# A change to a kernel

A Trainium2 kernel in raw Bass. Each change is traced through the code before it is run; then its result is given, and at the end why.

## The inputs

From the reference program:

~~~python
D_MODEL = 1024
BATCH = 1
SEQ = 512
DEPTH = 1
CHUNK = 64
N_PREV_CHUNKS = 8
BAND_CHUNKS = N_PREV_CHUNKS + 1
N_HEADS = 16
HEAD_DIM = 64
D_ATTN = N_HEADS * HEAD_DIM
D_CONV = D_MODEL
CONV_WIDTH = 3
MAX_REL = 256
D_FF = 4 * D_MODEL
N_BRANCHES = 2
EPS = 1e-6
NEG_INF = -1e30
DEPTH_2 = 2
F32 = jnp.float32
N_MIXERS = 4
GRID_W = 64
MEM_LEN = 256
NORM_EPS = 1e-6
ATT_HEADS = 16
ATT_KV_HEADS = 4
ATT_HEAD_DIM = D_MODEL // ATT_HEADS
ATT_Q_W = ATT_HEADS * ATT_HEAD_DIM
ATT_KV_W = ATT_KV_HEADS * ATT_HEAD_DIM
ROPE_THETA = 10000.0
WINDOW = 128
ATT_BLOCK = 128
NA_ROWS_MAX = 8
NA_COLS = 16
NA_QCOLS = 16
NA_KCOLS = NA_QCOLS + NA_COLS
X_HEADS = 4
X_HEAD_DIM = 128
X_W = X_HEADS * X_HEAD_DIM
HG_KEY_DIM = 128
HG_HEADS = D_MODEL // HG_KEY_DIM
HG_VAL_DIM = D_MODEL // HG_HEADS
HG_W = HG_HEADS * HG_KEY_DIM
HG_CHUNK = 16
SSM_INNER = 2 * D_MODEL
SSM_HEAD_DIM = 64
SSM_HEADS = SSM_INNER // SSM_HEAD_DIM
SSM_GROUPS = 8
SSM_HEADS_PER_GROUP = SSM_HEADS // SSM_GROUPS
def setup_inputs(seed=0):
    out = dict(first_inputs(seed))
    for name, value in second_inputs(seed + 1).items():
        if name != "x":
            out[name + "_2"] = value
    return out
def setup_inputs(seed=0):
    import zlib
    import numpy as np
    out = dict(_drawn_inputs(seed))
    spreads = {}
    factors = {'q_norm_g': 8.0,
     'k_norm_g': 8.0,
     'conv_b': 4.901,
     'b_gate': 8.0,
     'mem_norm_g_2': 4.602,
     'a_sink_2': 8.0,
     'b_lb_logits_2': 60.632,
     'ffn_conv_b_2': 4.283,
     'b_norm_g_2': 8.0}
    for name, (base, spread) in spreads.items():
        noise = np.random.default_rng([zlib.crc32(name.encode()), seed]).standard_normal(out[name].shape)
        drawn = base * np.exp(spread * noise) if base else spread * noise
        out[name] = jnp.asarray(drawn.astype(out[name].dtype))
    for name, factor in factors.items():
        out[name] = (out[name] * factor).astype(out[name].dtype)
    return out
~~~

## The kernel

This version passes the check below. Parts that the changes do not touch are left out, as marked.

~~~python
import itertools
from contextlib import ExitStack
import numpy as np
import concourse.bass as bass
from concourse import mybir
F32 = mybir.dt.float32
F32R = mybir.dt.float32r
ALU = mybir.AluOpType
ACT = mybir.ActivationFunctionType
P = 128
T = 512
D = 1024
DT = D // P
# ... lines 14 to 20 stand in the diff
HEADS, HEAD_DIM, CHUNK, MAX_REL = 16, 64, 64, 256
FF1 = 4 * D
HALF = FF1 // P // 2
# ... lines 24 to 26 left out
MEM = 256
KV_HEADS = 4
X_HEADS = 4
FF2 = 2816 // P
HG_HEADS, HG_CHUNK = 8, 16
CHUNKS = T // HG_CHUNK
BLOCK_CHUNKS = P // HG_CHUNK
LEAD = {"qkv", "up0", "memkv", "a_in", "a_out", "ffn_in0", "b_in", "b_out", "ffn_in1"}
# ... lines 35 to 40 left out
PARAM_COLS = {}
# ... lines 42 to 47 left out
    PARAM_COLS[_name] = _at
    _at += _n
PARAM_W = _at
# ... lines 51 to 58 left out
MASK_COLS = {}
# ... lines 60 to 63 left out
MASK_W = _at
class Stage:
    def __init__(self, name, cbs, kt, first_slot, first_cb, prev):
        self.name, self.cbs, self.kt = name, cbs, kt
# ... lines 68 to 79 left out
class Order:
    def __init__(self, eng, own):
        self.eng, self.own, self.count, self.last = eng, own, {}, None
    def wait(self):
        if self.last is not None:
            self.eng.wait_ge(*self.last)
    def __call__(self, ins, sem=None):
        sem = self.own if sem is None else sem
        ins.then_inc(sem, 1)
        self.count[sem] = self.count.get(sem, 0) + 1
        self.last = (sem, self.count[sem])
# ... lines 91 to 95 left out
        self.first, self.tiles, self.second = first, tiles, second
# ... lines 97 to 100 left out
    def __init__(self, q, k, width, bias, scale, sink, v, out_part, out_cols, last, dst, heads_bias=None):
        self.q, self.k, self.width, self.bias, self.scale, self.sink = q, k, width, bias, scale, sink
        self.v, self.out_part, self.out_cols, self.last, self.dst = v, out_part, out_cols, last, dst
        self.heads_bias = heads_bias
def build(nc, stream, x_in, mem_in, consts_in, rope_in, params_in, masks_in, ext_in, out):
    stages = {}
    slot = cb = 0
    prev = None
    for name, cbs, kt in STAGES:
# ... lines 110 to 115 left out
    with ExitStack() as ctx:
        def sem(name):
            return ctx.enter_context(nc.semaphore(name))
        KB = 1024
# ... lines 120 to 125 left out
        x_res = sb("x_res", [DT, T], 48 * KB)
        h_hi = sb("h_hi", [DT, T], 64 * KB, F32R)
        h_lo = sb("h_lo", [DT, T], 80 * KB, F32R)
        consts = sb("consts", [CONST_W], 96 * KB)
        at = 96 * KB + -(-4 * CONST_W // 32) * 32
        masks = sb("masks", [MASK_W], at, mybir.dt.uint8)
        at += -(-MASK_W // 32) * 32
        params = sb("params", [PARAM_W], at)
        at += -(-4 * PARAM_W // 32) * 32
        small = {}
# ... lines 136 to 150 left out
        def ar(name, shape, kb, dtype=F32):
            return sb(name, shape, arena + int(kb * KB), dtype)
        square = ar("square", [2, T], 70)
        rms = ar("rms", [T], 74)
# ... lines 155 to 158 left out
        o_all = ar("o_all", [DT, T], 0)
        o_lo1 = ar("o_lo1", [DT, T], 0, F32R)
        o_hi1 = ar("o_hi1", [DT, T], 32, F32R)
        y_conv = ar("y_conv", [DT, T], 48)
        y_lo = ar("y_lo", [DT, T], 48, F32R)
        y_hi = ar("y_hi", [DT, T], 16, F32R)
# ... lines 165 to 172 left out
        mem = ar("mem", [DT, MEM], 80)
        mem_k = [ar(f"mem_k{i}", [X_HEADS, MEM], 80 + 8 * i) for i in range(2)]
        mem_v = [ar(f"mem_v{i}", [MEM // P, X_HEADS * P], 84 + 8 * i) for i in range(2)]
        o2 = ar("o2", [12, T], 0)
        o_lo2 = ar("o_lo2", [12, T], 0, F32R)
        o_hi2 = ar("o_hi2", [12, T], 24, F32R)
        o_hi3 = Joined(ar("o_hi_x", [X_HEADS, T], 24, F32R), X_HEADS, sb("o_hi_heads", [HG_HEADS, T], 80 * KB, F32R))
        q_win = ar("q_win", [DT, T], 24)
        k_win = ar("k_win", [2, T], 40)
        v_win = ar("v_win", [BLOCKS, KV_HEADS * HEAD_DIM], 44)
        xq = ar("xq", [X_HEADS, T], 48)
        probs2 = ar("probs2", [P_BUFS, T], 56)
        probs2_t = ar("probs2_t", [2, T], 68)
        y_all = sb("y_all", [DT, T], 64 * KB)
# ... lines 187 to 193 stand in the diff
            ar(n, [T], 46 + 2 * i) for i, n in enumerate(
                ["hg_key_f", "hg_key_b", "hg_qd_f", "hg_qd_b", "hg_grow_f", "hg_grow_b", "hg_qb_f", "hg_qb_b"])]
        hg_s_f, hg_s_b, hg_ke_f, hg_ke_b = [ar(n, [BLOCKS, P], 62 + 2 * i) for i, n in enumerate(
# ... lines 197 to 201 left out
        hg_state_f = ar("hg_state_f", [BLOCKS - 1, P], 90)
        hg_state_b = ar("hg_state_b", [BLOCKS - 1, P], 92)
# ... lines 204 to 208 left out
        def param(name, i=0):
            c = PARAM_COLS[name]
            return params[:, c + i:c + i + 1]
        acc = [ctx.enter_context(nc.psum_tensor(f"acc{i}", [P, T], F32)) for i in range(BANKS)]
        ps_s = [ctx.enter_context(nc.psum_tensor(f"ps_s{i}", [P, T], F32)) for i in range(2)]
# ... lines 214 to 220 stand in the diff
        mem_loaded = sem("mem_loaded")
        loaded = [sem(f"loaded{i}") for i in range(RING)]
# ... lines 223 to 229 left out
        dve_own = sem("dve_own")
        setup_done = sem("setup_done")
        setup_act = sem("setup_act")
        h_ready = sem("h_ready")
        o_ready = sem("o_ready")
        y_ready = sem("y_ready")
# ... lines 236 to 256 left out
        pn_ready = sem("pn_ready")
        pt_made = sem("pt_made")
# ... lines 259 to 264 stand in the diff
        rope_ready = sem("rope_ready")
        gelu_ready = sem("gelu_ready")
# ... lines 267 to 285 left out
        for pair in range(HEADS // 2):
            for t, parity in itertools.product(range(BLOCKS), range(2)):
                h, off = 2 * pair + parity, HEAD_DIM * parity
                cols, last = slice(t * P, (t + 1) * P), parity == 1 and t == BLOCKS - 1
# ... lines 290 to 297 left out
                units_win.append(Unit(
                    q=q_win[off:off + HEAD_DIM, pair, cols], k=k_win[off:off + HEAD_DIM, kv // 2, lo * P:hi * P],
                    width=(hi - lo) * P, bias=consts[:, m:m + (hi - lo) * P], scale=1.0, sink=(param("sink", h), small["neg_sink"][:, h:h + 1]),
                    v=[v_win[:, b, kv * HEAD_DIM:(kv + 1) * HEAD_DIM] for b in range(lo, hi)],
                    out_part=off, out_cols=(t * P, (t + 1) * P), last=last, dst=o2[:, pair, :]))
        for layer in range(2):
            for h in range(X_HEADS):
                for t in range(BLOCKS):
                    units_x[layer].append(Unit(
                        q=xq[:, h, t * P:(t + 1) * P], k=mem_k[layer][:, h, :], width=MEM, bias=small["zero"][:].to_broadcast([P, MEM]),
                        scale=float(P) ** -0.5, sink=None, v=[mem_v[layer][:, b, h * P:(h + 1) * P] for b in range(MEM // P)],
                        out_part=0, out_cols=(t * P, (t + 1) * P), last=t == BLOCKS - 1,
                        dst=o2[:, h + (0 if layer else DT), :]))
        CONV_TILES = stages["conv"].cbs * DT // len(units1)
        conv_turn = lambda c: ((c + 1) * DT - 1) // CONV_TILES + 1
        XQ_FIRST, XQ_TILES = 13, 3
        xq_turn = lambda c: ((c - XQ_FIRST + 1) * DT - 1) // XQ_TILES + 1
# ... lines 315 to 322 stand in the diff
        HEAD_TILES = [0, 8, 16, 26, 36, 40]
        b_in_turn = lambda j: ((j + 1) * DT - 1) // B_IN_TILES
        block = ctx.enter_context(nc.Block())
# ... lines 326 to 334 stand in the diff
            for s in range(2, RING):
                sp.dma_start(w_raw[:, s, :], stream[s]).then_inc(loaded[s], 16)
            sp.dma_start(masks_f32[:], masks_in).then_inc(masks_loaded, 16)
            with sp.Fori(1, n_slots // RING, 1) as it:
                for s in range(RING):
                    sp.wait_ge(slot_done, it * RING + (s + 1 - RING))
                    sp.dma_start(w_raw[:, s, :], stream[bass.ds(it * RING + s, 1)].rearrange("a p n -> p (a n)"))\
                        .then_inc(loaded[s], 16)
            for i in range(0, DT, 2):
                sp.wait_ge(x_ready, 3 * DT + i + 2)
                sp.dma_start(out[:, i:i + 2, :], x_res[:, i:i + 2, :]).then_inc(stored, 16)
            sp.wait_ge(stored, 16 * DT // 2)
        @block.gpsimd
        def _(pool):
            def split(slot):
                s = slot % RING
                pool.wait_ge(loaded[s], 16 * (slot // RING + 1))
                raw = w_raw[:, s, :]
                hi = w_hi[:, s, :, :].rearrange("p t n -> p (t n)")
                lo = w_lo[:, s, :, :].rearrange("p t n -> p (t n)")
                nc.gpsimd.tensor_copy(hi, raw).then_inc(hi_made, 1)
                pool.wait_ge(hi_made, slot + 1)
                nc.gpsimd.tensor_tensor(lo, raw, f32(hi), ALU.subtract).then_inc(split_made, 1)
            nc.gpsimd.memset(small["zero"][:], 0.0).then_inc(zero_made, 1)
            pool.wait_ge(zero_made, 1)
            for slot in range(n_slots):
                split(slot)
        def lagged(cbs, first, upto):
            plan, nxt = {}, 0
            for c in range(first, cbs + 1):
                n_ = min(upto - nxt, upto if c == cbs else min(2, c - nxt))
                plan[c] = list(range(nxt, nxt + n_))
                nxt += n_
# ... lines 368 to 375 stand in the diff
                t_free[:] = [(sem_, value)]
            def three_passes(st, ps, s, t, x_hi, x_lo, k, cols):
# ... lines 378 to 383 left out
            def bank_free(st, c):
                if c < BANKS:
                    if st.prev is not None:
                        pe.wait_ge(st.prev.free, st.prev.cbs - BANKS + c + 1)
                else:
                    pe.wait_ge(st.free, c - (BANKS - 1))
# ... lines 390 to 414 left out
            def block_tiles(st, first, end, x_hi, x_lo, cols=T):
                for tile in range(first, end):
                    c, k = divmod(tile, st.kt)
                    if k == 0:
                        bank_free(st, c)
                    if tile % SLOT_TILES == 0:
                        pe.wait_ge(split_made, st.first_slot + tile // SLOT_TILES + 1)
                    three_passes(st, acc[st.bank(c)][:, 0:cols], (st.first_slot + tile // SLOT_TILES) % RING,
                                 tile % SLOT_TILES, x_hi, x_lo, k, cols)
# ... lines 424 to 433 left out
            def waits_for(sem_, first):
                return lambda k: pe.wait_ge(sem_, first + k + 1)
            def sum_square(i, tiles, ones, cols=T, sq=square):
# ... lines 437 to 439 left out
                pe.wait_ge(sq_ready, n["sq"] + 1)
                nc.tensor.matmul(ps_t[:, 0:cols], ones, sq[:, n["sq"] % sq.shape[1], 0:cols],
                                 start=(i == 0), stop=(i == tiles - 1)).then_inc(sq_used, 1)
# ... lines 443 to 458 left out
            def attention(units, p, p_t, also):
                u0 = n["unit"]
                def scores(j):
# ... lines 462 to 464 left out
                    if u0 + 2 * j >= 2:
                        pe.wait_ge(s_used, u0 + 2 * j)
                    blocks = pair[0].width // P
                    for b in range(blocks):
                        cols = slice(b * P, (b + 1) * P)
                        for i, u in enumerate(pair):
# ... lines 471 to 473 left out
                def turn(i):
                    u = units[i]
                    take_t(pt_ready, u0 + i + 1)
                    pe.wait_ge(pn_ready, u0 + i + 1)
                    src = p[:, (u0 + i) % P_BUFS, :]
                    for b in range(u.width // P):
                        mm = nc.tensor.transpose(ps_t[:, b * P:(b + 1) * P], src[:, b * P:(b + 1) * P], const("ident"))
# ... lines 481 to 488 stand in the diff
                    for b, i in order if rows < P else sorted(order, key=lambda at: at[1]):
                        u = pair[i]
                        mm = nc.tensor.matmul(ps_o[u.out_part:u.out_part + rows, u.out_cols[0]:u.out_cols[1]], u.v[b],
                                              p_t[:, (u0 + 2 * j + i) % 2, b * P:(b + 1) * P],
                                              start=(b == 0), stop=(b == blocks - 1))
# ... lines 494 to 500 stand in the diff
                    scores(j + LOOK)
                    if j:
                        weigh(j - 1)
                    for i in (2 * j, 2 * j + 1):
                        turn(i)
                        for work in also.get(i, []):
                            work()
                weigh(len(units) // 2 - 1)
                n["unit"] += len(units)
# ... lines 510 to 514 left out
            lead(st, h_hi, h_lo, waits_for(h_ready, 0), first_norm)
# ... lines 516 to 531 left out
            for c in range(st.cbs):
                if c % 2 == 0:
                    products(st, c, o_hi1, o_lo1, ready=waits_for(o_ready, 0) if c == 0 else None)
                else:
                    products(st, c, y_hi, y_lo, ready=waits_for(y_ready, 0) if c == 1 else None)
            looped(stages["out"], 4, h_hi, h_lo, ready=waits_for(m_ready, 0))
            for half in range(2):
                looped(stages[f"up{half}"], 4, h_hi, h_lo, ready=waits_for(h_ready, n["h"]),
# ... lines 540 to 542 left out
            def post_norm():
                n["rms"] += 1
                n["y"] += 1
                take_t(rms_ready, n["rms"])
                pe.wait_ge(y_sq_used, DT * n["y"])
                for b in range(BLOCKS):
# ... lines 549 to 555 stand in the diff
            def conv_mlp(layer):
                looped(stages[f"ffn_in{layer}"], 4, h_hi, h_lo, ready=waits_for(h_ready, n["h"]), then=input_norm)
                n["h"] += DT
                st = stages[f"ffn_out{layer}"]
                for c in range(st.cbs):
# ... lines 561 to 565 left out
            def mixer_out(st, x_hi):
                for c in range(BANKS, st.cbs):
# ... lines 568 to 570 left out
            lead(st, h_hi, h_lo, waits_for(h_ready, n["h"]), input_norm)
# ... lines 572 to 580 left out
            mem_st = stages["memkv"]
            def mem_sums():
                for i in range(DT):
                    sum_square(i, DT, const("ones"), MEM, mem)
            def mem_lead(k):
                pe.wait_ge(h_ready, 3 * DT + k + 1)
                lead_step(mem_st, k, h_hi, h_lo, MEM)
            also = {i: [] for i in range(len(units_win) + len(units_x[0]))}
            first_xq, end_xq = XQ_FIRST * DT, st.cbs * DT
            for i, a in enumerate(range(first_xq, end_xq, XQ_TILES)):
                also[i].append(lambda a=a: block_tiles(st, a, min(a + XQ_TILES, end_xq), h_hi, h_lo))
            also[MEM_SUMS].append(mem_sums)
            for k in range(DT):
                also[MEM_LEAD[k]].append(lambda k=k: mem_lead(k))
# ... lines 595 to 603 stand in the diff
            also[X_FIRST - 2 * LOOK - 1].append(mem_ready)
            out_st = stages["a_out"]
            def out_lead(k):
                pe.wait_ge(o_ready, DT + k + 1)
                lead_step(out_st, k, o_hi2, o_lo2)
            for k, turn_ in enumerate(A_OUT_TURNS):
                also[X_FIRST + turn_].append(lambda k=k: out_lead(k))
            n["h"] += DT
            attention(units_win + units_x[0], probs2, probs2_t, also)
# ... lines 613 to 615 left out
            mixer_out(st, o_hi2)
            conv_mlp(0)
            st = stages["b_in"]
            lead(st, h_hi, h_lo, waits_for(h_ready, n["h"]), input_norm)
            n["h"] += DT
            def head_in(h, j):
                if h < HG_HEADS:
                    first = (X_HEADS + 5 * h) * DT
# ... lines 624 to 627 left out
            def out_lead(k):
                pe.wait_ge(o_ready, DT + 12 + k + 1)
                lead_step(stages["b_out"], k, o_hi3, o_lo2)
            first = X_HEADS * DT
            block_tiles(st, first, first + B_IN_TILES, h_hi, h_lo)
            pe.wait_ge(st.free, X_HEADS)
# ... lines 634 to 636 left out
            def head_scores(h, part):
# ... lines 638 to 655 left out
                if part == 0:
                    if h:
                        pe.wait_ge(hg_chain, h)
                    else:
                        pe.wait_ge(s_used, n["unit"])
# ... lines 661 to 663 left out
                else:
                    pe.wait_ge(hg_s, 3 * h + part)
# ... lines 666 to 673 left out
            def head_keys(h, d):
                take_t(hg_ke, 2 * h + d + 1)
                for b in range(BLOCKS):
                    mm = nc.tensor.transpose(ps_t[:, b * P:(b + 1) * P], hg_block_k[d][:, b * P:(b + 1) * P], const("ident"))
                mm.then_inc(hg_ket, 1)
            def head_updates(h, d):
# ... lines 680 to 683 left out
                for b in range(BLOCKS - 1):
                    src = b + d
                    mm = nc.tensor.matmul(bank[:, b * P:(b + 1) * P], [hg_ke_f, hg_ke_b][d][:, src, :], hg_v[:, src, :],
                                          start=True, stop=True)
# ... lines 688 to 694 stand in the diff
                    if b:
                        parts.append((hg_state_f[:, b - 1, :], hg_qb_f[:, cols]))
                    if b < BLOCKS - 1:
                        parts.append((hg_state_b[:, b, :], hg_qb_b[:, cols]))
                    for i, (left, right) in enumerate(parts):
                        mm = nc.tensor.matmul(ps_o[:, cols], left, right, start=(i == 0), stop=(i == len(parts) - 1))
# ... lines 701 to 735 left out
        def _(act):
            n = {"sq": 0, "y": 0, "rms": 0, "unit": 0}
            def squared(src, cols=T, sq=square):
                bufs = sq.shape[1]
                if n["sq"] >= bufs:
                    act.wait_ge(sq_used, n["sq"] - bufs + 1)
                nc.scalar.activation(sq[:, n["sq"] % bufs, 0:cols], src, ACT.Square).then_inc(sq_ready, 1)
                n["sq"] += 1
            def post_norm(st, sq=square):
                for i in range(DT):
                    if i < 2:
                        act.wait_ge(sq_used, n["sq"])
# ... lines 748 to 755 left out
                    nc.scalar.activation(sq[:, i % 2, :], src, ACT.Square).then_inc(y_sq, 1)
                n["y"] += 1
                root(n["y"], 1.0 / D, small["eps_d"][:], BLOCKS, summed=y_sum)
            def root(sums, scale, eps, cols=T, dst=rms, summed=sq_used):
                act.wait_ge(summed, sums)
                if n["rms"]:
                    act.wait_ge(rms_used, n["rms"])
                nc.scalar.activation(dst[:, 0:cols], ps_t[:, 0:cols], ACT.Sqrt, scale=scale, bias=eps).then_inc(rms_ready, 1)
                n["rms"] += 1
            def norm(src, sem_, first, cols=T, sq=square):
                for i in range(DT):
                    act.wait_ge(sem_, first + i + 1)
                    squared(src[:, i, 0:cols], cols, sq)
                root(n["sq"], 1.0 / D, small["eps_d"][:], cols)
            def attention(units, p, p_t, also):
                u0 = n["unit"]
                def exps(i):
# ... lines 773 to 775 left out
                    act.wait_ge(s_used, u0 + i + 1)
                    nc.scalar.activation(p[:, b, 0:u.width], p[:, b, 0:u.width], ACT.Exp, scale=-1.0,
                                         bias=small["neg_max"][:, b:b + 1],
                                         accum_out=small["row_sum"][:, b:b + 1]).then_inc(p_ready, 1)
                    if u.sink is not None:
                        nc.scalar.activation(small["sink_exp"][:, b:b + 1], u.sink[0], ACT.Exp,
                                             bias=small["neg_max"][:, b:b + 1]).then_inc(sink_ready, 1)
# ... lines 783 to 785 left out
                def take(i):
                    u, b = units[i], (u0 + i) % 2
                    act.wait_ge(pt_made, u0 + i + 1)
                    if u0 + i >= 2:
                        act.wait_ge(pv_done, u0 + i // 2 * 2)
                    nc.scalar.activation(p_t[:, b, 0:u.width], ps_t[:, 0:u.width], ACT.Copy).then_inc(pt_ready, 1)
                def load_bias(i):
                    if i >= len(units) or units[i].heads_bias is None or not units[i].heads_bias[1]:
                        return
                    h = units[i].heads_bias[0]
                    if h >= 2:
                        act.wait_ge(s_used, u0 + i - i % 2)
                    act.dma_start(toeplitz[:, h % 2, :], ext_in[h]).then_inc(bias_in[h % 2], 16)
                for i in range(2):
# ... lines 800 to 816 stand in the diff
                if c < 2 * DT:
                    act.wait_ge(st.free, c + 1)
                    squared(qk[:, c, :])
                if c:
                    root(DT + c, 1.0, small["eps_q"][:])
            act.wait_ge(setup_done, 2)
            nc.scalar.activation(small["lb_exp"][:], small["lb_exp"][:], ACT.Exp).then_inc(setup_act, 1)
            attention(units1, probs, probs_t, {})
            for c in range(2 * DT):
                act.wait_ge(stages["gate"].free, c + 1)
                nc.scalar.activation(gates[:, c, :], gates[:, c, :], ACT.Tanh, scale=0.5,
                                     bias=small["half_gate_b"][:, c:c + 1]).then_inc(gate_ready, 1)
            norm(x_res, stages["out"].free, 0)
            act.dma_start(mem[:], mem_in).then_inc(mem_loaded, 16)
            act.wait_ge(y_ready, DT)
# ... lines 832 to 842 left out
            also = {MEM_INPUT + 1 + i // 2: lambda i=i: mem_squares([i, i + 1]) for i in range(0, DT, 2)}
# ... lines 844 to 853 left out
            def head_act(h, j, func, done):
                if 0 <= h < HG_HEADS:
                    act.wait_ge(st.free, X_HEADS + 5 * h + j + 1)
# ... lines 857 to 868 left out
            def head_keys(h, d):
# ... lines 870 to 872 left out
                nc.scalar.activation([hg_ke_f, hg_ke_b][d][:].rearrange("p b n -> p (b n)"), ps_t[:], ACT.Copy).then_inc(hg_ke, 1)
            head_in(0)
            for h in range(HG_HEADS):
# ... lines 876 to 884 left out
                for d, way in enumerate("fb"):
                    act.wait_ge(hg_rest, 2 * h + d + 1)
                    end, near, rest = (end_f, end_b)[d][:, 1:CHUNKS + 1], (near_f, near_b)[d][:], hg_in[h % 2][:, 2 + d, :]
# ... lines 888 to 893 left out
                nc.scalar.activation(hg_v[:].rearrange("p b n -> p (b n)"), ps_t[:], ACT.Copy).then_inc(v_ready, 1)
# ... lines 895 to 902 left out
            norm(x_res, x_ready, 2 * DT)
            gelus(1)
            post_norm(stages["ffn_out1"], sq=ffn_tmp)
# ... lines 906 to 912 stand in the diff
                    step(nc.vector.tensor_copy(hi, src))
                    step.wait()
                    step(nc.vector.tensor_tensor(lo, src, f32(hi), ALU.subtract), sem_)
                else:
                    step(nc.vector.tensor_scalar(hi, src, gain, None, ALU.mult))
                    step.wait()
                    step(nc.vector.scalar_tensor_tensor(lo, src, gain, f32(hi), ALU.mult, ALU.subtract), sem_)
            def invert_rms(dst, src=rms, cols=T):
                n["rms"] += 1
                dve.wait_ge(rms_ready, n["rms"])
                step.wait()
                step(nc.vector.reciprocal(dst[:, 0:cols], src[:, 0:cols]), rms_used)
            def layer_input(src, gain, cols=T, tiles=range(DT)):
                for i in tiles:
                    split(src[:, i, 0:cols], h_hi[:, i, 0:cols], h_lo[:, i, 0:cols], h_ready, gain(i))
# ... lines 928 to 980 left out
            def attention(units, p, also):
                u0 = n["unit"]
                def top(i):
                    u, b = units[i], (u0 + i) % P_BUFS
                    dve.wait_ge(s_ready, u0 + i + 1)
# ... lines 986 to 989 left out
                    if u0 + i >= P_BUFS:
                        dve.wait_ge(pt_made, u0 + i - P_BUFS + 1)
                    step(nc.vector.tensor_tensor_reduce(p[:, b, 0:u.width], ps_s[(u0 + i) % 2][:, 0:u.width], u.bias, -u.scale,
                                                        3e38 if u.sink is None else u.sink[1], ALU.add, ALU.min,
                                                        small["neg_max"][:, b:b + 1]), s_used)
                def scales(j):
                    if 2 * j >= len(units):
                        return
                    b = (u0 + 2 * j) % P_BUFS
                    total, inverse = small["row_sum"][:, b:b + 2], small["inv_sum"][:, b:b + 2]
                    dve.wait_ge(p_ready, u0 + 2 * j + 2)
                    if units[2 * j].sink is not None:
                        n["sink"] += 2
                        dve.wait_ge(sink_ready, n["sink"])
                        step(nc.vector.tensor_tensor(total, total, small["sink_exp"][:, b:b + 2], ALU.add))
                        step.wait()
                    step(nc.vector.reciprocal(inverse, total))
                    step.wait()
# ... lines 1008 to 1019 stand in the diff
                        top(2 * j + 1)
                step.wait()
                for j in range(LOOK):
                    tops(j)
                scales(0)
                for j in range(len(units) // 2):
                    tops(j + LOOK)
# ... lines 1027 to 1065 stand in the diff
            for c in range(st.cbs):
                if c < 2 * DT:
# ... lines 1068 to 1070 left out
                for i in plan.get(c, []):
                    invert_rms(rstd)
                    step.wait()
                    step(nc.vector.scalar_tensor_tensor(qk[:, i, :], qk[:, i, :], param("q_g") if i < DT else
# ... lines 1075 to 1080 stand in the diff
                step.wait()
                step(nc.vector.tensor_tensor(low, ex(d, 0), ex(d, 1), ALU.add))
# ... lines 1083 to 1085 left out
                step(nc.vector.tensor_tensor(low, ex(d, 1), one, ALU.mult))
                step.wait()
                step(nc.vector.tensor_scalar(one, low, -1.0, 1.0, ALU.mult, ALU.add))
            conv_st = stages["conv"]
            def conv(c):
                i, part = divmod(c, 3)
                t_, u = ffn_tmp[:, 0, :], ffn_tmp[:, 1, :]
                scaled(conv_st, c, t_ if part == 0 else u)
                step.wait()
                if part == 1:
                    w = [param("conv_w", 8 * k + i) for k in range(3)]
                    step(nc.vector.tensor_tensor(u, u, t_, ALU.mult))
                    step.wait()
                    step(nc.vector.tensor_scalar(t_, u, w[2], param("conv_b", i), ALU.mult, ALU.add))
                    step.wait()
                    step(nc.vector.scalar_tensor_tensor(t_[:, 1:T], u[:, 0:T - 1], w[1], t_[:, 1:T], ALU.mult, ALU.add))
                    step.wait()
                    step(nc.vector.scalar_tensor_tensor(t_[:, 2:T], u[:, 0:T - 2], w[0], t_[:, 2:T], ALU.mult, ALU.add))
                elif part == 2:
                    step(nc.vector.tensor_tensor(y_conv[:, i, :], u, t_, ALU.mult))
            also = {i: [] for i in range(len(units1) + 1)}
            for c in range(conv_st.cbs):
                also[conv_turn(c)].append(lambda c=c: conv(c))
# ... lines 1109 to 1119 stand in the diff
            for i in range(DT):
                for b in range(2):
# ... lines 1122 to 1124 left out
                    step(nc.vector.scalar_tensor_tensor(g, g, 1.0, acc[st.bank(2 * i + b)][:], ALU.add, ALU.mult), st.free)
                step.wait()
                step(nc.vector.tensor_tensor(gates[:, i, :], gates[:, i, :], gates[:, DT + i, :], ALU.add))
                split(gates[:, i, :], h_hi[:, i, :], h_lo[:, i, :], m_ready)
            st = stages["out"]
            for i in range(DT):
                dve.wait_ge(slot_done, st.made(i))
                step.wait()
                step(nc.vector.scalar_tensor_tensor(x_res[:, i, :], acc[st.bank(i)][:], 0.5, x_res[:, i, :], ALU.mult, ALU.add),
# ... lines 1134 to 1151 left out
            def conv_mlp(layer, next_gain):
                invert_rms(rstd_in)
                st = stages[f"ffn_in{layer}"]
                def conv(i):
# ... lines 1156 to 1163 left out
                    step(nc.vector.scalar_tensor_tensor(t_[:, 0:T - 1], g[:, 1:T], w[2], t_[:, 0:T - 1], ALU.mult, ALU.add),
                         conv_ready)
                def hidden(i):
# ... lines 1167 to 1170 left out
                    step(nc.vector.tensor_tensor(t_, up, t_, ALU.mult))
                    split(t_, hid_hi[:, i, :], hid_lo[:, i, :], hid_ready)
# ... lines 1173 to 1175 left out
                take_y(stages[f"ffn_out{layer}"], ffn_tmp)
                add_norm(lambda i: param("norm_g", 32 * layer + 24 + i), next_gain)
# ... lines 1178 to 1184 stand in the diff
            st = stages["a_in"]
            plan = lagged(XQ_FIRST, BANKS, 10)
            for c in range(XQ_FIRST):
# ... lines 1188 to 1194 left out
                for i in plan.get(c, []):
                    dst = q_win[:, i, :] if i < DT else k_win[:, i - DT, :]
# ... lines 1197 to 1207 left out
            mem_st = stages["memkv"]
            def mem_block(c):
# ... lines 1210 to 1212 left out
                else:
                    feat_v(mem_st, c, normed, MEM)
# ... lines 1215 to 1218 left out
            also = {i: [] for i in range(len(units_win) + len(units_x[0]))}
            for c in range(XQ_FIRST, st.cbs):
                also[xq_turn(c)].append(lambda c=c: scaled(st, c, xq[:, c - 12, :]))
            also[MEM_INPUT].append(lambda: dve.wait_ge(mem_loaded, 16))
            for i in range(DT):
                also[MEM_INPUT + i // 2].append(lambda i=i: layer_input(mem, lambda i: param("mem_g", i), MEM, [i]))
            also[MEM_SUMS + 1].append(lambda: invert_rms(rstd_in, cols=MEM))
            for c in range(mem_st.cbs):
# ... lines 1227 to 1238 stand in the diff
            st = stages["b_in"]
            for j in range(X_HEADS):
                scaled(st, j, xq[:, j, :])
            def head_in(h, j):
                if h < HG_HEADS:
                    scaled(st, X_HEADS + 5 * h + j, hg_in[h % 2][:, j, :])
                else:
                    for i in [(4, 5), (), (6, 7), (8, 9), (10,)][j]:
                        split_out(i, o_hi3)
            attention(units_x[1], probs2, {b_in_turn(j): [lambda j=j: head_in(0, j)] for j in range(5)})
            for s_ in (hg_s_f, hg_s_b):
                step.wait()
                step(nc.vector.memset(s_[:], 0.0))
            by_chunk = lambda ap: ap.rearrange("p (c t) -> p c t", t=HG_CHUNK)
            key, qd, grow, qb = (hg_key_f, hg_key_b), (hg_qd_f, hg_qd_b), (hg_grow_f, hg_grow_b), (hg_qb_f, hg_qb_b)
            small_of = lambda name, d: small[name + "_" + "fb"[d]]
# ... lines 1255 to 1259 left out
            def head_decays(h):
# ... lines 1261 to 1276 left out
                for d in range(2):
                    b_, end, near = hg_in[h % 2][:, 2 + d, :], (end_f, end_b)[d], (near_f, near_b)[d]
# ... lines 1279 to 1302 left out
            def head_levels(h):
                def decayed(dst, src, d, side, level, half, done=None):
                    by = near_of(d, side, level)
                    if half is None:
                        src, dst, by = by_chunk(src), by_chunk(dst), by.unsqueeze(2).to_broadcast([P, CHUNKS, HG_CHUNK])
                    else:
# ... lines 1309 to 1311 left out
                        dst = pick(dst) if side else dst.rearrange("p (s c t) -> p s c t", c=m, t=HG_CHUNK)
# ... lines 1313 to 1333 left out
            def head_scores(h, part):
                dve.wait_ge(hg_st, 3 * h + part + 1)
                into = [hg_s_f, hg_s_b]
                def keep(d, level, bank, at, done=None):
                    m = MASK_COLS["fb"[d] + str(level)]
                    mask = masks[:, m:m + (P if level == 0 else P // 2)]
                    if level == 0:
                        dst = into[d][:]
# ... lines 1342 to 1344 left out
                    else:
                        half = HG_CHUNK << (level - 1)
                        spans = P // half // 2
                        dst = into[d][:].rearrange("p b (s x t) -> p b s x t", x=2, t=half)[:, :, :, 1 - d, :]
# ... lines 1349 to 1364 left out
            def head_states(h):
                for d, state in enumerate([hg_state_f, hg_state_b]):
# ... lines 1367 to 1369 left out
                    for i in range(BLOCKS - 1):
                        b = BLOCKS - 2 - i if d else i
                        done = hg_chain if d and i == BLOCKS - 2 else None
# ... lines 1373 to 1375 left out
                        else:
                            over = b + d
                            step(nc.vector.scalar_tensor_tensor(state[:, b, :], state[:, b + 2 * d - 1, :], blk[:, over:over + 1],
                                                                u_[:, b, :], ALU.mult, ALU.add), done)
            def head_out(h):
                invert_rms(rstd_head, ffn_tmp[:, 1, :])
                step.wait()
                step(nc.vector.scalar_tensor_tensor(o2[:, X_HEADS + h, :], ps_o[:], param("b_norm_g", h), rstd_head[:], ALU.mult, ALU.mult),
                     o_taken)
# ... lines 1385 to 1390 stand in the diff
                    head_in(h + 1, 0)
                if h:
# ... lines 1393 to 1401 left out
                head_scores(h, 0)
                head_in(h + 1, 3)
# ... lines 1404 to 1410 stand in the diff
            head_out(HG_HEADS - 1)
            split_out(X_HEADS + HG_HEADS - 1, o_hi3)
# ... lines 1413 to 1423 left out
def shape_constants():
# ... lines 1425 to 1443 left out
    masks = np.concatenate([keep[c] for c in MASK_COLS], 1).astype(np.float32)
# ... lines 1445 to 1448 left out
def layout(a):
# ... lines 1450 to 1470 left out
    tiles = np.concatenate([np.asarray(o).reshape(-1, P, P) for o in order])
    at = 0
    for name, cbs, kt in STAGES:
# ... lines 1474 to 1479 left out
    params = np.concatenate([
# ... lines 1481 to 1486 left out
    consts, rope, masks = shape_constants()
# ... lines 1488 to 1499 left out
~~~

## The check

Each version is built for the chip and then run in the instruction-level simulator with its race detector on. The run must end, and the outputs must be finite and agree with the reference within bounds. A version can fail by a data race, a semaphore race, a deadlock, NaN or inf, wrong values, a read of memory that it has not written, or a refusal by the build. The simulator fills memory that was never written with NaN and refuses most reads of bytes that still belong to an earlier tile.

## Change 1, to the kernel above

~~~diff
--- before.py
+++ after.py
@@ -14,7 +14,7 @@
 BLOCKS = T // P
 EPS = 1e-6
 NEG = -1e30
-X_PARTS = 4
+X_CUTS = [0, 1, 2, 4, 6, 8]
 RING = 6
 SLOT_TILES = 8
 BANKS = 4
@@ -187,7 +187,7 @@
         hid_hi = ar("hid_hi", [FF2, T], 0, F32R)
         hid_lo = ar("hid_lo", [FF2, T], 44, F32R)
         hid_tmp = ar("hid_tmp", [FF2, T], 44)
-        masks_f32 = ar("masks_f32", [MASK_W], 0)
+        masks_f32 = ar("masks_f32", [MASK_W], 92)
         hg_in = [ar(f"hg_in{i}", [5, T], 24 + 10 * i) for i in range(2)]
         hg_v = ar("hg_v", [BLOCKS, P], 44)
         (hg_key_f, hg_key_b, hg_qd_f, hg_qd_b, hg_grow_f, hg_grow_b, hg_qb_f, hg_qb_b) = [
@@ -214,7 +214,7 @@
         ps_t = ctx.enter_context(nc.psum_tensor("ps_t", [P, T], F32))
         ps_o = ctx.enter_context(nc.psum_tensor("ps_o", [P, T], F32))
         params_loaded = sem("params_loaded")
-        x_loaded = [sem(f"x_loaded{i}") for i in range(X_PARTS)]
+        x_loaded = [sem(f"x_loaded{i}") for i in range(len(X_CUTS) - 1)]
         small_in = sem("small_in")
         masks_loaded = sem("masks_loaded")
         rope_loaded = sem("rope_loaded")
@@ -259,6 +259,7 @@
         pt_ready = sem("pt_ready")
         pv_done = sem("pv_done")
         o_taken = sem("o_taken")
+        o_copied = sem("o_copied")
         gate_ready = sem("gate_ready")
         conv_ready = sem("conv_ready")
         qk_ready = sem("qk_ready")
@@ -315,8 +316,9 @@
         MEM_INPUT = xq_turn(stages["a_in"].cbs - 1)
         MEM_SUMS = MEM_INPUT + DT // 2 + 1
         MEM_LEAD = [MEM_INPUT + 1 + k for k in range(4)] + [MEM_SUMS, MEM_SUMS, MEM_SUMS + 1, MEM_SUMS + 2]
-        MEM_FIRST, MEM_TILES = MEM_LEAD[-1] + 2, 3
-        mem_turn = lambda c: MEM_FIRST + ((c - BANKS + 1) * DT - 1) // MEM_TILES + 1
+        MEM_FIRST, MEM_UNITS = MEM_LEAD[-1] + 2, 38
+        mem_cut = [(stages["memkv"].cbs - BANKS) * DT * i // MEM_UNITS for i in range(MEM_UNITS + 1)]
+        mem_turn = lambda c: MEM_FIRST + next(i for i in range(MEM_UNITS) if mem_cut[i + 1] >= (c - BANKS + 1) * DT) + 1
         A_OUT_TURNS = [2, 3, 4, 5, 6, 7, 8, 9, 10, 12, 15]
         X_FIRST = len(units_win)
         B_IN_TILES = 3
@@ -326,9 +328,7 @@
         @block.sync
         def _(sp):
             sp.dma_start(w_raw[:, 0, :], stream[0]).then_inc(loaded[0], 16)
-            sp.dma_start(params[:], params_in).then_inc(params_loaded, 16)
-            for i in range(X_PARTS):
-                part = slice(i * DT // X_PARTS, (i + 1) * DT // X_PARTS)
+            for i, part in enumerate(map(slice, X_CUTS[:-1], X_CUTS[1:])):
                 sp.dma_start(x_res[:, part, :], x_in[:, part, :]).then_inc(x_loaded[i], 16)
             sp.dma_start(w_raw[:, 1, :], stream[1]).then_inc(loaded[1], 16)
             sp.dma_start(consts[:], consts_in).then_inc(small_in, 16)
@@ -368,8 +368,13 @@
             return plan
         @block.tensor
         def _(pe):
-            n = {"sq": 0, "y": 0, "rms": 0, "v": 0, "unit": 0, "o": 0, "h": 0}
+            n = {"sq": 0, "y": 0, "rms": 0, "v": 0, "unit": 0, "o": 0, "copied": 0, "h": 0}
             t_free = []
+            def out_free():
+                if n["copied"]:
+                    pe.wait_ge(o_copied, n["copied"])
+                if n["o"]:
+                    pe.wait_ge(o_taken, n["o"])
             def take_t(sem_, value):
                 if t_free:
                     pe.wait_ge(*t_free[0])
@@ -481,8 +486,7 @@
                     mm.then_inc(pt_made, 1)
                 def weigh(j):
                     pair = units[2 * j:2 * j + 2]
-                    if n["o"]:
-                        pe.wait_ge(o_taken, n["o"])
+                    out_free()
                     pe.wait_ge(pt_ready, u0 + 2 * j + 2)
                     blocks, rows = pair[0].width // P, pair[0].v[0].shape[1]
                     order = [(b, i) for b in range(blocks) for i in range(2)]
@@ -494,7 +498,7 @@
                         if b == blocks - 1:
                             mm.then_inc(pv_done, 1)
                     if pair[1].last:
-                        n["o"] += 1
+                        n["copied"] += 1
                 for j in range(LOOK):
                     scores(j)
                 for j in range(len(units) // 2):
@@ -549,7 +553,7 @@
                     mm = nc.tensor.matmul(ps_t[:, b:b + 1], rstd_in[:, b * P:(b + 1) * P], const("ones")[:, 0:1],
                                           start=True, stop=True)
                 mm.then_inc(y_sum, 1)
-                pe.wait_ge(o_taken, n["o"])
+                out_free()
                 pe.wait_ge(y_diag, n["y"])
                 nc.tensor.matmul(ps_o[:], const("ones"), normed[:, 1, :], start=True, stop=True).then_inc(y_rstd, 1)
                 n["o"] += 1
@@ -595,9 +599,9 @@
             for c in range(BANKS, mem_st.cbs):
                 if c % 8 >= 4:
                     also[mem_turn(c) + 1].append(lambda c=c: transpose_v(mem_st, c, normed[:, c % 2, :], MEM // P))
-            for i in range((mem_st.cbs - BANKS) * DT // MEM_TILES):
-                first = BANKS * DT + MEM_TILES * i
-                also[MEM_FIRST + i].append(lambda first=first: block_tiles(mem_st, first, first + MEM_TILES, h_hi, h_lo, MEM))
+            for i in range(MEM_UNITS):
+                first, end = BANKS * DT + mem_cut[i], BANKS * DT + mem_cut[i + 1]
+                also[MEM_FIRST + i].append(lambda first=first, end=end: block_tiles(mem_st, first, end, h_hi, h_lo, MEM))
             def mem_ready():
                 pe.wait_ge(stages["a_in"].free, stages["a_in"].cbs)
                 pe.wait_ge(mem_st.free, mem_st.cbs)
@@ -688,7 +692,7 @@
                 mm.then_inc(hg_u, 1)
             def head_out(h):
                 pe.wait_ge(hg_chain, h + 1)
-                pe.wait_ge(o_taken, n["o"])
+                out_free()
                 for b in range(BLOCKS):
                     cols = slice(b * P, (b + 1) * P)
                     parts = [(hg_v[:, b, :], hg_s_f[:, b, :]), (hg_v[:, b, :], hg_s_b[:, b, :])]
@@ -800,17 +804,26 @@
                     load_bias(i)
                 for i in range(2 * LOOK):
                     exps(i)
+                def out_of(j):
+                    if units[2 * j + 1].last:
+                        act.wait_ge(pv_done, u0 + 2 * j + 2)
+                        nc.scalar.activation(units[2 * j + 1].dst, ps_o[:], ACT.Copy).then_inc(o_copied, 1)
                 for j in range(len(units) // 2):
                     for i in (2 * j, 2 * j + 1):
                         take(i)
+                        if j and i == 2 * j:
+                            out_of(j - 1)
                         exps(i + 2 * LOOK)
                         if i in also:
                             also[i]()
+                out_of(len(units) // 2 - 1)
                 n["unit"] += len(units)
+            act.dma_start(params[:], params_in).then_inc(params_loaded, 16)
             act.wait_ge(setup_done, 1)
-            for i in range(DT):
-                act.wait_ge(x_loaded[X_PARTS * i // DT], 16)
-                squared(x_res[:, i, :])
+            for part, (first, end) in enumerate(zip(X_CUTS[:-1], X_CUTS[1:])):
+                act.wait_ge(x_loaded[part], 16)
+                for i in range(first, end):
+                    squared(x_res[:, i, :])
             root(DT, 1.0 / D, small["eps_d"][:])
             st = stages["qkv"]
             for c in range(2 * DT + 1):
@@ -906,7 +919,7 @@
         @block.vector
         def _(dve):
             step = Order(dve, dve_own)
-            n = {"y": 0, "rms": 0, "v": 0, "unit": 0, "sink": 0}
+            n = {"y": 0, "rms": 0, "v": 0, "unit": 0, "sink": 0, "o": 0}
             def split(src, hi, lo, sem_, gain=None):
                 step.wait()
                 if gain is None:
@@ -1008,12 +1021,6 @@
                     for i in range(2):
                         part = p[:, b + i, 0:units[2 * j + i].width]
                         step(nc.vector.tensor_scalar(part, part, inverse[:, i:i + 1], None, ALU.mult), pn_ready)
-                def out_of(j):
-                    u = units[2 * j + 1]
-                    if u.last:
-                        dve.wait_ge(pv_done, u0 + 2 * j + 2)
-                        step.wait()
-                        step(nc.vector.tensor_copy(u.dst, ps_o[:]), o_taken)
                 def tops(j):
                     if 2 * j < len(units):
                         top(2 * j)
@@ -1027,39 +1034,38 @@
                     for work in also.get(2 * j, []):
                         work()
                     scales(j + 1)
-                    if j:
-                        out_of(j - 1)
                     for work in also.get(2 * j + 1, []):
                         work()
-                out_of(len(units) // 2 - 1)
                 n["unit"] += len(units)
+                n["o"] += sum(u.last for u in units)
             for dst, value in [("eps_d", EPS), ("eps_q", HEAD_DIM * EPS), ("eps_v", EPS)]:
                 step.wait()
                 step(nc.vector.memset(small[dst][:], value), setup_done if dst == "eps_v" else None)
             dve.wait_ge(params_loaded, 16)
-            for i in range(X_PARTS):
-                dve.wait_ge(x_loaded[i], 16)
-                layer_input(x_res, lambda i: param("norm1_g", i), tiles=range(i * DT // X_PARTS, (i + 1) * DT // X_PARTS))
-            dve.wait_ge(masks_loaded, 16)
-            step.wait()
-            step(nc.vector.tensor_copy(masks[:], masks_f32[:]))
+            for part, (first, end) in enumerate(zip(X_CUTS[:-1], X_CUTS[1:])):
+                dve.wait_ge(x_loaded[part], 16)
+                layer_input(x_res, lambda i: param("norm1_g", i), tiles=range(first, end))
             step.wait()
             step(nc.vector.tensor_scalar(small["k_g8"][:], param("k_g"), float(HEAD_DIM) ** 0.5, None, ALU.mult))
-            step.wait()
-            c = PARAM_COLS["sink"]
-            step(nc.vector.tensor_scalar(small["neg_sink"][:], params[:, c:c + HEADS], -1.0, None, ALU.mult))
-            step.wait()
-            c = PARAM_COLS["b_gate"]
-            step(nc.vector.tensor_scalar(small["half_gate_b"][:], params[:, c:c + 16], 0.5, None, ALU.mult))
             lb = lambda d, l: params[:, PARAM_COLS["lb_logits"] + 16 * d + 8 * l:PARAM_COLS["lb_logits"] + 16 * d + 8 * l + 8]
             ex = lambda d, l: small["lb_exp"][:, 16 * d + 8 * l:16 * d + 8 * l + 8]
-            for d in range(2):
-                step.wait()
-                step(nc.vector.tensor_tensor(small["lower"][:, 8 * d:8 * d + 8], lb(d, 0), lb(d, 1), ALU.max))
-                for l in range(2):
-                    step.wait()
-                    step(nc.vector.tensor_tensor(ex(d, l), lb(d, l), small["lower"][:, 8 * d:8 * d + 8], ALU.subtract),
-                         setup_done if d == 1 and l == 1 else None)
+            def later_constants():
+                dve.wait_ge(masks_loaded, 16)
+                step.wait()
+                step(nc.vector.tensor_copy(masks[:], masks_f32[:]))
+                step.wait()
+                c = PARAM_COLS["sink"]
+                step(nc.vector.tensor_scalar(small["neg_sink"][:], params[:, c:c + HEADS], -1.0, None, ALU.mult))
+                step.wait()
+                c = PARAM_COLS["b_gate"]
+                step(nc.vector.tensor_scalar(small["half_gate_b"][:], params[:, c:c + 16], 0.5, None, ALU.mult))
+                for d in range(2):
+                    step.wait()
+                    step(nc.vector.tensor_tensor(small["lower"][:, 8 * d:8 * d + 8], lb(d, 0), lb(d, 1), ALU.max))
+                    for l in range(2):
+                        step.wait()
+                        step(nc.vector.tensor_tensor(ex(d, l), lb(d, l), small["lower"][:, 8 * d:8 * d + 8], ALU.subtract),
+                             setup_done if d == 1 and l == 1 else None)
             invert_rms(rstd_in)
             st = stages["qkv"]
             plan = lagged(st.cbs, BANKS, 2 * DT)
@@ -1075,6 +1081,8 @@
                                                         small["k_g8"][:], rstd[:], ALU.mult, ALU.mult), qk_ready)
                 if c >= 2 * DT:
                     tok_v(v_tok1[:, :, (c - 2 * DT) * P:(c - 2 * DT + 1) * P])
+                if c == 2 * DT:
+                    later_constants()
             dve.wait_ge(setup_act, 1)
             for d in range(2):
                 low, one = small["lower"][:, 8 * d:8 * d + 8], small["one_less"][:, 8 * d:8 * d + 8]
@@ -1109,11 +1117,12 @@
             attention(units1, probs, also)
             for work in also[len(units1)]:
                 work()
-            for i in range(DT):
-                split(y_conv[:, i, :], y_hi[:, i, :], y_lo[:, i, :], y_ready)
-            for i in range(DT):
-                split(o_all[:, i, :], o_hi1[:, i, :], o_lo1[:, i, :], o_ready)
             for c in range(2 * DT):
+                if c < DT:
+                    split(y_conv[:, c, :], y_hi[:, c, :], y_lo[:, c, :], y_ready)
+                else:
+                    dve.wait_ge(o_copied, c - DT + 1)
+                    split(o_all[:, c - DT, :], o_hi1[:, c - DT, :], o_lo1[:, c - DT, :], o_ready)
                 scaled(stages["gate"], c, gates[:, c, :])
             st = stages["proj"]
             dve.wait_ge(gate_ready, 2 * DT)
@@ -1178,7 +1187,9 @@
             def mixer_out(layer):
                 take_y(stages["ab"[layer] + "_out"], square)
                 add_norm(lambda i: param("norm_g", 32 * layer + 8 + i), lambda i: param("norm_g", 32 * layer + 16 + i))
-            def split_out(i, o_hi):
+            def split_out(i, o_hi, taken=None):
+                if taken is not None:
+                    dve.wait_ge(o_copied, taken)
                 split(o2[:, i, :], o_hi[:, i, 0:T], o_lo2[:, i, :], o_ready)
             layer_input(x_res, lambda i: param("norm_g", i))
             invert_rms(rstd_in)
@@ -1227,12 +1238,13 @@
                 also[MEM_FIRST + c // 2 - 1 if c < BANKS else mem_turn(c)].append(lambda c=c: mem_block(c))
                 if c >= BANKS:
                     also[mem_turn(c) + 1].append(lambda c=c: mem_tokens(c))
+            first_o = n["o"]
             for i in range(DT):
-                also[X_FIRST + i].append(lambda i=i: split_out(i, o_hi2))
+                also[X_FIRST + i].append(lambda i=i: split_out(i, o_hi2, first_o + i + 1))
             for j in range(X_HEADS - 1):
-                also[X_FIRST + max(DT, BLOCKS * (j + 1) + 1)].append(lambda j=j: split_out(DT + j, o_hi2))
+                also[X_FIRST + max(DT, BLOCKS * (j + 1) + 1)].append(lambda j=j: split_out(DT + j, o_hi2, first_o + DT + j + 1))
             attention(units_win + units_x[0], probs2, also)
-            split_out(DT + X_HEADS - 1, o_hi2)
+            split_out(DT + X_HEADS - 1, o_hi2, n["o"])
             mixer_out(0)
             conv_mlp(0, lambda i: param("norm_g", 32 + i))
             invert_rms(rstd_in)
@@ -1385,6 +1397,7 @@
                 dve.wait_ge(hg_silu_g, h + 1)
                 step.wait()
                 step(nc.vector.tensor_tensor(o2[:, X_HEADS + h, :], o2[:, X_HEADS + h, :], hg_in[h % 2][:, 4, :], ALU.mult))
+            x_o = n["o"]
             for h in range(HG_HEADS):
                 head_decays(h)
                 if h < HG_HEADS - 1:
@@ -1404,7 +1417,7 @@
                 head_scores(h, 1)
                 if h == HG_HEADS - 2:
                     for i in range(X_HEADS):
-                        split_out(i, o_hi3)
+                        split_out(i, o_hi3, x_o)
                 head_in(h + 1, 4)
                 head_scores(h, 2)
             head_states(HG_HEADS - 1)
~~~

### Trace

1. Hunks in order.
 - `X_PARTS` becomes `X_CUTS = [0,1,2,4,6,8]`: five x parts and five `x_loaded` semaphores.
 - `masks_f32` moves from arena 0 to arena 92.
 - New semaphore `o_copied`.
 - The memkv tiles spread over `MEM_UNITS = 38` turns through `mem_cut`.
 - The params DMA moves from the SP queue to the ACT queue.
 - PE gets `n["copied"]` and `out_free()`, used in `weigh`, `post_norm` and `head_out`.
 - ACT gets `out_of(j)`, copying `ps_o` into `dst`; the DVE `out_of` goes, and with it its `wait_ge(pv_done, ...)`.
 - The masks, sink, gate and lb setup moves into `later_constants`, at c = 16 of qkv.
 - The y/o splits interleave with the gate blocks.
 - `split_out` gains `taken`.

2. x parts. SP sends slices 0:1, 1:2, 2:4, 4:6, 6:8. ACT and DVE zip the same cuts and wait `x_loaded[part] >= 16` before those tiles. All 8 tiles are covered once. Params: ACT issues an HWDGE DMA, which is legal. DVE waits `params_loaded` 16 before `layer_input`. ACT's later uses come after `setup_done` 2, itself behind that DVE wait.

3. Does the delayed `setup_done` 2 deadlock? `lagged(24, 4, 16)` gives 2 tiles at c = 4, 5, 6, then one per c, ending with i = 15 at c = 16. ACT's loop ends with `root(24)` at c = 16, its 17th root, needing `rms_used` 16, which i = 14 supplies. DVE takes root 17, does `tok_v`, then `later_constants`. ACT then waits `setup_done` 2, and DVE waits `setup_act` after the loop. No cycle. `half_gate_b` is written before the second `setup_done`, in a chain of `step.wait()`.

4. `masks_f32` at arena 92: what shares those bytes during qkv is partly in left-out lines. The printed users, `mem_v[1]` and `hg_state_b`, come far later. Nothing printed conflicts.

5. `ps_o` handover, pair j-1 last. PE: `weigh(j-1)`, `turn(2j)`, `turn(2j+1)`, then `weigh(j)` with `out_free()`. ACT: `take(2j)`, then `out_of(j-1)` waiting `pv_done >= u0+2j`. `take(2j)` needs `turn(2j)`, which PE issues before `weigh(j)`. No cycle. The PE write of the next head waits `o_copied`, so ACT's read and PE's write do not share the bank in time. The last units lie at odd indices: parity 1 with t = 3 for windows, index 4h+3 for X heads.

6. Counts. Eight copies in attention 1, as the `o_copied` waits c-DT+1 up to 8 expect. `first_o` = 8; windows add 8 and X heads 4, giving 20; `units_x[1]` adds 4, so `x_o` = 24. `split_out(9)` sits in `also[73]`: it needs the copy of unit 71's head, made by ACT after `take(72)`. Pair 36 was normalised at DVE iteration 35, so `turn(72)` can run. It closes.

7. memkv turns. 12 blocks × 8 = 96 tiles; `mem_cut[38]` = 96. `xq_turn(15)` = 8, so `MEM_INPUT` = 8, `MEM_SUMS` = 13, `MEM_FIRST` = 17 with 16 a_in and 16 memkv blocks. Block 15 ends at turn 54, `mem_turn(15)` = 55, its tokens at 56. `mem_ready` is at 64 - 2·LOOK - 1. `top` waits `pt_made` with `P_BUFS` = 6 buffers (56 to 68 KB at 2 KB each), so LOOK above 2 would already stall; at LOOK = 2 the turn is 59. After 56, so no deadlock.

8. The removed block. The old DVE `out_of(len(units) // 2 - 1)` waited `pv_done >= u0 + len(units)`, so DVE left each attention with every PE transpose and weigh finished. What does DVE touch next in each case?
 - After attention 2: `split_out(11, o_hi2, n["o"])` waits `o_copied` 20, behind ACT's `pv_done` wait. Ordered.
 - After attention 1: `split(y_conv[:, 0, :], y_hi...)` writes arena 16 with no such wait. Score operands are safe, since each `top` waited `s_ready`. Whether `v_tok1` lies there is in left-out lines.
 - After attention 3: the code goes straight to `for s_ in (hg_s_f, hg_s_b): step.wait(); step(nc.vector.memset(s_[:], 0.0))`.

9. Bytes in that third case. `hg_s_f` is at arena 62 to 64 KB, `hg_s_b` at 64 to 66. `probs2` starts at 56, one 2 KB buffer each, so buffer 3 is 62 to 64 KB. Which unit holds it? `u0` for `units_x[1]`: 64 (units1, 16 heads × 4 blocks, matching 8 lasts and `CONV_TILES` = 24·8/64 = 3) + 64 + 16 = 144. Unit 15 has buffer 159 % 6 = 3. So `hg_s_f` covers the probabilities of the last unit, of which the 256 used columns are the first 1 KB.

10. Is PE's read ordered before the memset? PE reads them in `turn(15)`: `nc.tensor.transpose(ps_t..., src...)`. DVE: at iteration 6, `also[12]`, `scales(7)` writing the normalised units 14 and 15 with `pn_ready`, then `also[13]`. `b_in_turn` gives 2, 5, 7, 10, 13, so `head_in(0, 4)` is there. Iteration 7 has `scales(8)`, which returns at once, and no work. Then the memset. `step.wait()` waits only DVE's own last instruction.

11. Could `head_in(0, 4)` order it? It consumes b_in block 8, tiles up to 39 of the head part. PE does 3 tiles ahead and, by the pacing that `b_in_turn` mirrors, reaches 40 around turn 12; the exact wiring is left out. Its consumer is at DVE index 13, before iteration 7; PE's `turn(15)` comes later in program order. The completion of an earlier matmul says nothing of a later transpose. `pn_ready` runs from DVE to PE, the wrong direction. On DVE, `pt_made` was waited only by `top`, for unit 15 at most up to unit 9. Nothing printed orders the pair.

12. `hg_s_b` is buffer 4, last used by unit 10, and is not the trouble. The head-phase X splits wait `x_o`, but long after the memset.

13. Ranking. The semaphore counts, bank handover and turn spreading close. The first printed unordered access is DVE's memset of `hg_s_f` against PE's transpose of unit 15 out of `probs2`, formerly ordered by the removed `pv_done` wait. An early memset would also zero live probabilities, but the race detector should report first. An earlier race of `y_hi` is possible but unseen. The forecast is a data race.

Verdict before the run: it fails with a data race (chance of passing: 10 in 100).

### Result

The version failed with a data race.

~~~text
RaceCondition: Single-core race (core 0)
READ(probs2_113) without proper synchronization with prior op WRITE(hg_s_f_131) which is DVE instruction #1449, but this READ is only synchronized with DVE instructions through #1447.
Prior Instruction I-19495 : DVE Memset wait:S[free_b_in]>=9 out=[dt.float32@hg_s_f_131_set:[[512, 128], [1, 512]]] mode=Const constant=0  update:S[dve_own]++1
Current Instruction I-10937 :  PE Matmult wait:S[pn_ready]>=160 out=[dt.float32@ps_t_set:[[512, 128], [1, 128]]] in=[dt.float32@consts_55_set:[[1568, 128], [1, 128]], dt.float32@probs2_113_set+1536:[[3072, 128], [1, 128]]] start_tensor_calc=True stop_tensor_calc=True is_transpose=True tile_size=(128, 128) tile_position=(0, 0) 
~~~

## Trying a fix

Steps 9 and 10 found this fault: DVE #1449 is the `hg_s_f` memset, and the PE read waiting `pn_ready` 160 is unit 15's transpose at `probs2` element 1536, buffer 3. Before the memset, DVE needs the lost `pv_done` wait, which also covers `probs2_t` reads.

~~~diff
--- before.py
+++ after.py
@@ -1259,4 +1259,5 @@
                         split_out(i, o_hi3)
             attention(units_x[1], probs2, {b_in_turn(j): [lambda j=j: head_in(0, j)] for j in range(5)})
+            dve.wait_ge(pv_done, n["unit"])
             for s_ in (hg_s_f, hg_s_b):
                 step.wait()
~~~

`n["unit"]` is 160 there, and `pv_done` reaches 160 only after the last weigh, which PE issues after `turn(15)`. That weigh needs ACT's `pt_ready` and earlier DVE work, nothing after the memset, so no cycle forms. The copies stay on ACT. The remaining risk is a second race in the head phase, in left-out lines; the restored wait gives DVE the order it had there before, which makes one unlikely. Chance of passing: 86 in 100.

The patched version passed the check.

The run confirms the patch for the checker: the race on `hg_s_f` is gone and none appears behind it; the patched version was not run on a chip. The patch cures the fault and keeps all of change 1. It gives up the overlap of both memsets with PE's last transposes and weighs. `pt_made` would already order unit 15's transpose; `pv_done` also orders the last `probs2_t` reads.

## Why change 1 failed

A write to reused bytes must be ordered after the last read of them completes, for example by a wait on that reader or through a chain of waits. For a reader on another engine, the writer's wait on its own last instruction gives that order only where that instruction already had it, which the memset's did not. The rule comes from the code and the message. Before the change, the `pv_done` wait inside DVE's `out_of` for the last pair protected these lines.

A chip is exposed too: the Trainium skill's architecture overview says that engines run independently and synchronise only through semaphores, so zeros could replace live probabilities (not run).

The trace in hindsight. Step 8 decided it by listing the removed `pv_done` wait; steps 9 and 10 hold.

Step 7's "LOOK above 2 would already stall" does not follow from `top`'s wait alone: with 6 buffers at 3, `top` waits for transposes of units 2j and 2j + 1, already scaled by `scales(j)`. `LOOK` itself is not printed.

Step 8's account of attention 1 skips `also[len(units1)]`: `conv_turn(23)` is 64, so `conv(23)` precedes the `y_conv` split.

Step 12's "is not the trouble" gives no reason, and `top` covers transposes only through unit 9, not unit 10. A longer chain exists: `scales(7)` waits `p_ready` 160, and ACT issues `exps(15)` only after `take(15 - 2 * LOOK)`, which waits `pt_made`. At `LOOK` = 2 that is `take(11)`, so unit 10's transpose is done before the memset of `hg_s_b`; at 3 this chain stops at unit 9. The repair orders it in either case.

Step 11's pacing rested on left-out lines. The `y_hi` doubt of step 13 is settled for the checker: the patched version leaves those lines alone and passes.

To carry over. When a copy moves to another engine, list every buffer that the removed wait also protected on the old engine, and check the first write to aliased bytes after each call, above all the last buffer's final read.
